# Low parts of the Strassen weight sums in the FFN: moved from the Vector engine to GpSimd, with the ring's semaphore counts merged

A Trainium2 kernel in raw Bass, reviewed for correctness before it was run.

## The reference

~~~python
import jax, jax.numpy as jnp
from jax import lax
import numpy as np
D_MODEL = 1024
BATCH = 1
SEQ = 512
DEPTH = 2
CHUNK = 64
LEFT_CHUNKS = 8
BAND = LEFT_CHUNKS + 1
N_HEADS = 16
HEAD_DIM = D_MODEL // N_HEADS
D_ATT = N_HEADS * HEAD_DIM
REL_CLIP = 128
N_REL = 2 * REL_CLIP + 1
D_RNN = ((4 * D_MODEL // 3 + 127) // 128) * 128
RNN_BLOCKS = 16
RNN_BLOCK_DIM = D_RNN // RNN_BLOCKS
CONV_WIDTH = 4
LRU_C = 8.0
D_FF = ((8 * D_MODEL // 3 + 127) // 128) * 128
EPS = 1e-6
IN_SPLITS = (D_RNN, 2 * D_RNN, 2 * D_RNN + D_ATT, 2 * D_RNN + 2 * D_ATT,
             2 * D_RNN + 3 * D_ATT, 2 * D_RNN + 3 * D_ATT + D_MODEL)
D_IN = 2 * D_RNN + 3 * D_ATT + 2 * D_MODEL
kernel_name = "hybrid_rglru_chunkattn_macaron"
def rms_norm(x, g):
    xf = x.astype(jnp.float32)
    ms = jnp.mean(xf * xf, axis=-1, keepdims=True)
    return (xf * lax.rsqrt(ms + EPS) * g.astype(jnp.float32)).astype(x.dtype)
def swiglu(h, w_gate, w_up, w_down):
    return (jax.nn.silu(h @ w_gate) * (h @ w_up)) @ w_down
def causal_depthwise_conv(x, w, b):
    S = x.shape[1]
    xp = jnp.pad(x, ((0, 0), (CONV_WIDTH - 1, 0), (0, 0)))
    out = b
    for j in range(CONV_WIDTH):
        out = out + xp[:, j:j + S] * w[j]
    return out
def block_diag_linear(x, w, b):
    B, S, _ = x.shape
    xb = x.reshape(B, S, RNN_BLOCKS, RNN_BLOCK_DIM)
    return jnp.einsum('bshi,hij->bshj', xb, w).reshape(B, S, D_RNN) + b
def rg_lru(x, w_a, b_a, w_x, b_x, lam):
    r = jax.nn.sigmoid(block_diag_linear(x, w_a, b_a).astype(jnp.float32))
    i = jax.nn.sigmoid(block_diag_linear(x, w_x, b_x).astype(jnp.float32))
    log_a = -LRU_C * r * jax.nn.softplus(-lam.astype(jnp.float32))
    a = jnp.exp(log_a)
    inp = jnp.sqrt(-jnp.expm1(2.0 * log_a)) * (i * x.astype(jnp.float32))
    def combine(left, right):
        a_l, b_l = left
        a_r, b_r = right
        return a_l * a_r, a_r * b_l + b_r
    _, h = lax.associative_scan(combine, (a, inp), axis=1)
    return h.astype(x.dtype)
def rel_bias_index():
    q_pos = np.arange(CHUNK)[:, None]
    k_pos = np.arange(BAND * CHUNK)[None, :] - LEFT_CHUNKS * CHUNK
    return np.clip(q_pos - k_pos, -REL_CLIP, REL_CLIP) + REL_CLIP
def chunked_attention(q, k, v, rel_table):
    B, S, H, Dh = q.shape
    N = S // CHUNK
    qc = q.reshape(B, N, CHUNK, H, Dh)
    pad = ((0, 0), (LEFT_CHUNKS, 0), (0, 0), (0, 0), (0, 0))
    kp = jnp.pad(k.reshape(B, N, CHUNK, H, Dh), pad)
    vp = jnp.pad(v.reshape(B, N, CHUNK, H, Dh), pad)
    band_idx = np.arange(N)[:, None] + np.arange(BAND)[None, :]
    kb = kp[:, band_idx].reshape(B, N, BAND * CHUNK, H, Dh)
    vb = vp[:, band_idx].reshape(B, N, BAND * CHUNK, H, Dh)
    valid = np.repeat(band_idx >= LEFT_CHUNKS, CHUNK, axis=1)
    bias = rel_table.astype(jnp.float32)[:, rel_bias_index()]
    s = jnp.einsum('bnqhd,bnkhd->bhnqk', qc, kb).astype(jnp.float32) * (HEAD_DIM ** -0.5)
    s = s + bias[None, :, None]
    s = jnp.where(valid[None, None, :, None, :], s, -1e30)
    p = jax.nn.softmax(s, axis=-1).astype(v.dtype)
    o = jnp.einsum('bhnqk,bnkhd->bnqhd', p, vb)
    return o.reshape(B, S, H * Dh)
def setup_inputs(seed: int = 0) -> dict:
    key = jax.random.key(seed)
    ks = jax.random.split(key, 32)
    nrm = lambda k, shape, scale: jax.random.normal(k, shape, jnp.float32) * scale
    gain = lambda k, shape: 1.0 + 0.02 * jax.random.normal(k, shape, jnp.float32)
    u = jax.random.uniform(ks[9], (DEPTH, D_RNN), jnp.float32, minval=0.9, maxval=0.999)
    a0 = u ** (1.0 / LRU_C)
    return {
        "x": nrm(ks[0], (BATCH, SEQ, D_MODEL), 1.0),
        "norm_ffn1": gain(ks[1], (DEPTH, D_MODEL)),
        "ffn1_w_gate": nrm(ks[2], (DEPTH, D_MODEL, D_FF), D_MODEL ** -0.5),
        "ffn1_w_up": nrm(ks[3], (DEPTH, D_MODEL, D_FF), D_MODEL ** -0.5),
        "ffn1_w_down": nrm(ks[4], (DEPTH, D_FF, D_MODEL), D_FF ** -0.5),
        "norm_mix": gain(ks[5], (DEPTH, D_MODEL)),
        "w_in": nrm(ks[6], (DEPTH, D_MODEL, D_IN), D_MODEL ** -0.5),
        "gate_bias": nrm(ks[7], (DEPTH, 2 * D_MODEL), 0.01),
        "conv_w": nrm(ks[8], (DEPTH, CONV_WIDTH, D_RNN), CONV_WIDTH ** -0.5),
        "conv_b": nrm(ks[10], (DEPTH, D_RNN), 0.01),
        "rg_w_a": nrm(ks[11], (DEPTH, RNN_BLOCKS, RNN_BLOCK_DIM, RNN_BLOCK_DIM), RNN_BLOCK_DIM ** -0.5),
        "rg_b_a": nrm(ks[12], (DEPTH, D_RNN), 0.01),
        "rg_w_x": nrm(ks[13], (DEPTH, RNN_BLOCKS, RNN_BLOCK_DIM, RNN_BLOCK_DIM), RNN_BLOCK_DIM ** -0.5),
        "rg_b_x": nrm(ks[14], (DEPTH, D_RNN), 0.01),
        "rg_lambda": jnp.log(a0) - jnp.log1p(-a0),
        "w_up_a": nrm(ks[15], (DEPTH, D_RNN, D_MODEL), D_RNN ** -0.5),
        "q_gain": gain(ks[16], (DEPTH, HEAD_DIM)),
        "k_gain": gain(ks[17], (DEPTH, HEAD_DIM)),
        "rel_table": nrm(ks[18], (DEPTH, N_HEADS, N_REL), 0.1),
        "w_up_b": nrm(ks[19], (DEPTH, D_ATT, D_MODEL), D_ATT ** -0.5),
        "w_out": nrm(ks[20], (DEPTH, D_MODEL, D_MODEL), D_MODEL ** -0.5),
        "norm_ffn2": gain(ks[21], (DEPTH, D_MODEL)),
        "ffn2_w_gate": nrm(ks[22], (DEPTH, D_MODEL, D_FF), D_MODEL ** -0.5),
        "ffn2_w_up": nrm(ks[23], (DEPTH, D_MODEL, D_FF), D_MODEL ** -0.5),
        "ffn2_w_down": nrm(ks[24], (DEPTH, D_FF, D_MODEL), D_FF ** -0.5),
    }
def reference(x, norm_ffn1, ffn1_w_gate, ffn1_w_up, ffn1_w_down, norm_mix, w_in, gate_bias,
              conv_w, conv_b, rg_w_a, rg_b_a, rg_w_x, rg_b_x, rg_lambda, w_up_a,
              q_gain, k_gain, rel_table, w_up_b, w_out,
              norm_ffn2, ffn2_w_gate, ffn2_w_up, ffn2_w_down):
    B, S, _ = x.shape
    for l in range(DEPTH):
        x = x + 0.5 * swiglu(rms_norm(x, norm_ffn1[l]), ffn1_w_gate[l], ffn1_w_up[l], ffn1_w_down[l])
        h = rms_norm(x, norm_mix[l])
        proj = h @ w_in[l]
        xr, yr, q, k, v, g_a, g_b = jnp.split(proj, IN_SPLITS, axis=-1)
        hr = rg_lru(causal_depthwise_conv(xr, conv_w[l], conv_b[l]),
                    rg_w_a[l], rg_b_a[l], rg_w_x[l], rg_b_x[l], rg_lambda[l])
        y_a = (jax.nn.gelu(yr) * hr) @ w_up_a[l]
        qh = rms_norm(q.reshape(B, S, N_HEADS, HEAD_DIM), q_gain[l])
        kh = rms_norm(k.reshape(B, S, N_HEADS, HEAD_DIM), k_gain[l])
        vh = v.reshape(B, S, N_HEADS, HEAD_DIM)
        y_b = chunked_attention(qh, kh, vh, rel_table[l]) @ w_up_b[l]
        gates = jnp.concatenate([g_a, g_b], axis=-1) + gate_bias[l]
        gate_a = jax.nn.sigmoid(gates[..., :D_MODEL])
        gate_b = jax.nn.sigmoid(gates[..., D_MODEL:])
        x = x + (gate_a * y_a + gate_b * y_b) @ w_out[l]
        x = x + 0.5 * swiglu(rms_norm(x, norm_ffn2[l]), ffn2_w_gate[l], ffn2_w_up[l], ffn2_w_down[l])
    return x
_drawn_inputs = setup_inputs
def setup_inputs(seed=0):
    import zlib
    import numpy as np
    out = dict(_drawn_inputs(seed))
    spreads = {}
    factors = {'norm_ffn1': 4.392,
     'norm_mix': 5.79,
     'gate_bias': 8.0,
     'rg_b_a': 23.293,
     'rg_b_x': 8.0,
     'q_gain': 8.0,
     'k_gain': 8.0,
     'rel_table': 7.362,
     'norm_ffn2': 4.984,
     'conv_b': 3.129}
    for name, (base, spread) in spreads.items():
        noise = np.random.default_rng([zlib.crc32(name.encode()), seed]).standard_normal(out[name].shape)
        drawn = base * np.exp(spread * noise) if base else spread * noise
        out[name] = __import__('jax').numpy.asarray(drawn.astype(out[name].dtype))
    for name, factor in factors.items():
        out[name] = (out[name] * factor).astype(out[name].dtype)
    return out
~~~

## The kernel before

This version passed the check below.

Parts that the change does not touch are left out, as marked.

~~~python
from contextlib import ExitStack
import numpy as np
import concourse.bass as bass
from concourse import mybir
F32, F32R = mybir.dt.float32, mybir.dt.float32r
ACT, ALU = mybir.ActivationFunctionType, mybir.AluOpType
P = 128
D, S, DEPTH = 1024, 512, 2
HEADS, HD, CHUNK = 16, 64, 64
REL_CLIP, CONV, LRU_C, EPS = 128, 4, 8.0, 1e-6
RNN = ((4 * D // 3 + P - 1) // P) * P
RB = RNN // 16
FF = ((8 * D // 3 + P - 1) // P) * P
KD, KR, KF, KS = D // P, RNN // P, FF // P, S // P
PAIR = 2 * P
TURNS = FF // PAIR
SLOTS, AHEAD = 4, 3
HALF = S // 2
FIRST = 2
UNITS = (KF - FIRST) // 4
PARTS = 7
RING_A11, RING_S2, RING_A12, RING_S1, RING_S3, RING_S4, RING_A22 = range(PARTS)
T1, T2, T3, T4 = range(4)
GATE_BANKS = (0, 1, 2, 6, 0, 1, 2)
UP_BANKS = ((4, 5), (3, 7))
IDLE_TURNS = (16, 4)
CW = 4 * PAIR
XR0, YR0, Q0 = 0, RNN, 2 * RNN
K0, V0, G0 = Q0 + D, Q0 + 2 * D, Q0 + 3 * D
NB = RNN // RB
REST, MAIN = P - RB, KR
GROUPS = [[0, 1], [2, 3], [4, 5, 11], [6, 7, 12, 13], [8, 14, 9, 15, 10]]
GATED = [b for group in GROUPS for b in group]
HELD = 4
ORDER = np.concatenate([np.r_[t * RB:(t + 1) * RB, MAIN * RB + t * REST:MAIN * RB + (t + 1) * REST] for t in range(KR)])
# ... lines 36 to 51 left out
UP_A = [G11A, G11A, G11B, G11B]
XR_CHUNKS = (KR // 2) * len(G8) + 1
UNIT_CHUNKS = PARTS + 4
FFN_CHUNKS = 4 + UNITS * UNIT_CHUNKS + (KD // 2) * len(G22)
MIX_CHUNKS = 2 * XR_CHUNKS + len(GROUPS) + sum(map(len, UP_A)) + 2 * KD + 2 * KD + KD + KD + KD
CHUNKS = 2 * FFN_CHUNKS + MIX_CHUNKS
def ring_at(l, f):
    return l * CHUNKS + f * (FFN_CHUNKS + MIX_CHUNKS)
PAR, NPAR = {}, 0
# ... lines 61 to 64 left out
RELW = 2 * REL_CLIP + 1
RELPAD = 3 * P - 1
RELROW = 5 * P
SCRATCH = 2048
LINE = 512
SMALL_END = 190
TURNED = [(0, KS * P, (0,)), (KS * P, KS * P, (1, 3)), (2 * KS * P, 2 * P, (2,))]
LATE, EARLY = (2, 3), (1, 0)
ENDS = [(0, KD // 2), (KD // 2, KD - 2), (KD - 2, KD - 1), (KD - 1, KD)]
BANDS_HELD = 3
X_PARTS = [(0, 2), (2, 4), (4, 8)]
HALF_LN2 = 0.5 * float(np.log(2.0))
TINY = 1e-37
# ... lines 78 to 97 left out
def trunk(nc, x_in, w_gate1, w_up1, w_down1, w_in, rg_band, w_up_a, w_up_b, w_out, w_gate2, w_up2, w_down2,
          params, rel_rev, first_gain, out):
    rel_rows = nc.dram_tensor("rel_rows", (DEPTH * HEADS, RELROW), F32)
    rel_band = nc.dram_tensor("rel_band", (DEPTH * HEADS, P, S), F32)
    ctx = ExitStack()
    with ctx:
        def sb(name, shape, dt=F32):
            return ctx.enter_context(nc.sbuf_tensor(name, shape, dt))
        def views(*parts):
            made = []
            with ExitStack() as scope:
                for n, (name, shape, dt) in enumerate(parts):
                    made.append(scope.enter_context(nc.sbuf_tensor(name, shape, dt)))
            return made
        def sem(name):
            return ctx.enter_context(nc.semaphore(name))
# ... lines 114 to 135 left out
        R = KR * S
# ... lines 137 to 157 left out
        TRI, N = P * (KS * (KS + 1) // 2), KD * S
# ... lines 159 to 171 left out
        ps = ctx.enter_context(nc.psum_tensor("ps", [P, 8, S], F32))
# ... lines 173 to 197 left out
        counted = {
            "hi_made": hi_made, "lo_made": lo_made, "chunk_begun": chunk_begun, "for_act": for_act,
            "silu_made": silu_made, "for_dve": for_dve, "square_made": square_made, "square_used": square_used, "square_split": square_split, "norm_hi": norm_hi, "norm_split": norm_split,
             "u_split": u_split, "gate_made": gate_made,
            "rstd_made": rstd_made,
            "to_split": to_split, "split_hi": split_hi, "split_lo": split_lo, "conv_begun": conv_begun,
            "conv_step": conv_step, "gated": gated, "tanh_made": tanh_made, "logs_made": logs_made,
            "diff_made": diff_made, "drive_made": drive_made, "scan_step": scan_step, "soft_step": soft_step,
            "lam_exp": lam_exp, "decay_made": decay_made, "gelu_made": gelu_made, "qk_made": qk_made,
            "qk_rstd": qk_rstd, "scored": scored, "exp_made": exp_made, "inv_made": inv_made,
            "late_prob": late_prob, "early_prob": early_prob, "heads_out": heads_out,
            "gb_made": gb_made, "gb_act": gb_act, "ga_act": ga_act, "col_turned": col_turned, "xr_scaled": xr_scaled,
            "band_masked": band_masked, "par_loaded": par_loaded,
            **{f"turned{e}": turned[e] for e in range(2)},
            **{f"bank_read{b}": bank_read[b] for b in range(8)},
            **{f"raw_loaded{s}": raw_loaded[s] for s in range(SLOTS)},
            **{f"band_loaded{n}": band_loaded[n] for n in range(BANDS_HELD)}}
        product, sum_made, sum_lo = sem("product"), sem("sum_made"), sem("sum_lo")
        held_loaded = [sem(f"held_loaded{n}") for n in range(4)]
        gate_scaled = sem("gate_scaled")
        t_step, t_made, t_high, t_split = sem("t_step"), sem("t_made"), sem("t_high"), sem("t_split")
        counted.update({"product": product, "sum_made": sum_made, "sum_lo": sum_lo, "gate_scaled": gate_scaled,
                        "t_step": t_step, "t_made": t_made, "t_high": t_high,
                        "t_split": t_split, **{f"held_loaded{n}": held_loaded[n] for n in range(4)}})
        par_free, gain_loaded = sem("par_free"), sem("gain_loaded")
        x_loaded = [sem(f"x_loaded{n}") for n in range(2 * len(X_PARTS))]
        rel_loaded, rel_padded, rel_stored, consts_made = (
            sem("rel_loaded"), sem("rel_padded"), sem("rel_stored"), sem("consts_made"))
        out_made, out_stored = [sem(f"out_made{h}") for h in range(2)], sem("out_stored")
        end_turned = [sem(f"end_turned{h}") for h in range(2)]
        def end_block(n, c):
            if c == 0:
                return ps[:, n * KS // 2:(n + 1) * KS // 2, :]
            a, b = ENDS[c]
            return ps[:, 2 * (c - 1) + n, 0:KS // 2 * (b - a) * P].rearrange("p (t w) -> p t w", t=KS // 2)
        STARTS = {"lo_made": SLOTS}
        def counts(**starts):
            return Counts(counted, {**STARTS, **starts})
        def mix_bank(n):
            return 2 + n % 6
        def laid(kind, *banks):
            return {(kind, t): b for t, b in enumerate(banks)}
        BANK = {**laid("xr", 2, 3, 4, 5, 2, 3, 4, 5, 2, 3, 4), **laid("gate", *[6, 7, 0, 1] * (NB // 2)),
                **laid("yr", 5, 2, 7, 6, 3, 4, 5, 2, 7, 6, 3), **laid("g", 4, 5, 6, 7, 2, 3, 4, 5),
                **laid("ua", 6, 7, 2, 3, 4, 5, 6, 7), **laid("qk", *[mix_bank(n) for n in range(2 * KD)])}
        V_BANKS = [4, 5, 2, 3, 6, 4, 5, 7]
        UB_T, OUT_T = 0, KD
        def x_bank(t):
            return KD // 2 + t % (KD // 2)
        TURN_BANK, OUT_BANK, GB_BANK = ((4, 5), (1, 3), (4, 5)), 6, 7
# ... lines 248 to 253 left out
        def _(sp):
            C = counts()
            place = [0]
            lows = [SLOTS]
            low_of_slot = [0] * SLOTS
            def load(src, shape, held=P, low=None):
                s = place[0] % SLOTS
                place[0] += 1
                if low_of_slot[s]:
                    sp.wait_ge(lo_made, low_of_slot[s])
                if low is None:
                    lows[0] += 1
# ... lines 266 to 268 left out
                dst = raw[0:held, s, 0:n].rearrange("p (a b) -> p a b", a=shape[0])
                sp.dma_start(dst, src).then_inc(raw_loaded[s], 16)
            def rows(w, kt):
                return w.rearrange("l (k p) n -> p (l k) n", p=P)
# ... lines 273 to 277 left out
            def ffn(w_gate, w_up, w_down, l, f, behind_first=None):
                g_, u_ = rows(w_gate, KD), rows(w_up, KD)
                if behind_first:
                    for w, (a, b), parts in ((g_, G8[0], (0, 1)), (u_, G8[0], (2,)), (g_, G8[1], ()), (u_, G8[1], ())):
                        load(w[:, bass.ds(l * KD + a, b - a), 0:PAIR], (b - a, PAIR))
                        for part in parts:
                            behind_first(part)
                else:
                    for w in (g_, u_):
                        for a, b in G8:
                            load(w[:, bass.ds(l * KD + a, b - a), 0:PAIR], (b - a, PAIR))
                def held(n, dst, j, g):
                    a, b = G8[g]
                    sp.dma_start(dst.rearrange("p (a b) -> p a b", a=b - a),
                                 g_[:, bass.ds(l * KD + a, b - a), j * PAIR:(j + 1) * PAIR]
                                 ).then_inc(held_loaded[n], 16)
                for unit in range(UNITS):
                    j = 1 + 2 * unit
                    if unit:
                        sp.wait_ge(sum_lo, ((2 * l + f) * UNITS + unit) * 4)
                        sp.wait_ge(lo_made, lows[0] - 4)
                    else:
                        sp.wait_ge(chunk_begun, AHEAD + ring_at(l, f) + (2 if behind_first else 1))
                    held(1, w_a21[:, :], j + 1, 0)
                    held(2, w_a22[:, :], j + 1, 1)
                    held(0, w_a11[:, :], j, 0)
                    held(3, w_a12, j, 1)
                    lows[0] += 3
                    for n in (j, j + 1):
                        for a, b in G8:
                            load(u_[:, bass.ds(l * KD + a, b - a), n * PAIR:(n + 1) * PAIR], (b - a, PAIR))
                pairs(w_down, KF, l, 0, KD // 2, G22)
            def u_moves(l, b):
                slot = (b - MAIN) % HELD
                sp.wait_ge(u_split, l * KR + pieces(b)[-1][0] + 1)
                if b - MAIN >= HELD:
                    sp.wait_ge(for_act, KD + gates_through(l, b - HELD))
                for t, first, last, to in pieces(b):
                    sp.dma_start(block_u[slot][to:to + last - first, :, :].bitcast(F32),
                                 u_parts[first:last, :, t, :].bitcast(F32)).then_inc(u_moved[slot], 16)
            def gates_move(l, b):
                sp.wait_ge(gate_made, gates_through(l, b))
                for t, first_row, last_row, to in pieces(b):
                    sp.dma_start(i_and_r[first_row:last_row, :, t, :],
                                 block_gates[(b - MAIN) % 2][to:to + last_row - first_row, :, :]
                                 ).then_inc(gates_moved[(b - MAIN) % 2], 16)
            def x_in_tiles(part):
                x_t = x_in.rearrange("b (t p) d -> p (b t) d", p=P)
                at = slice(X_PARTS[part][0] * P, X_PARTS[part][1] * P)
                for n in range(2):
                    toks = slice(n * KS // 2, (n + 1) * KS // 2)
                    sp.dma_start(x_tok[:, toks, at], x_t[:, toks, at]).then_inc(x_loaded[2 * part + n], 16)
            for l in range(DEPTH):
                final = l == DEPTH - 1
                if l:
                    sp.wait_ge(par_free, l)
                    sp.dma_start(par[:, :].rearrange("p (a n) -> p a n", a=1),
                                 params.rearrange("l p n -> p l n")[:, bass.ds(l, 1), :]).then_inc(par_loaded, 16)
# ... lines 336 to 338 left out
                def gate_weights(n):
                    first = 2 * RB * sum(len(group) for group in GROUPS[:n])
                    last = first + 2 * RB * len(GROUPS[n])
                    load(bands[:, bass.ds(l, 1), first:last], (1, last - first), RB)
                def half_pair(base, j, g):
                    a, b = G8[g]
                    load(win[:, bass.ds(l * KD + a, b - a), base + j * PAIR:base + (j + 1) * PAIR], (b - a, PAIR))
                def last_tile(base):
                    load(win[:, bass.ds(l * KD, KD), base + (KR - 1) * P:base + KR * P], (KD, P))
                pairs(w_in, KD, l, XR0, 3, G8)
# ... lines 349 to 377 left out
                pairs(w_in, KD, l, Q0, KD, G8)
                sp.wait_ge(band_masked, C.next(band_masked))
                sp.wait_ge(rel_stored, 32)
                def band_of(head):
                    n = head % BANDS_HELD
# ... lines 383 to 392 left out
                for t in range(KD + 1):
# ... lines 394 to 397 left out
                    if t >= 2:
                        sp.wait_ge(exp_made, C.next(exp_made, 2 * KS))
                        for head in range(BANDS_HELD + 2 * (t - 2), min(BANDS_HELD + 2 * (t - 1), HEADS)):
                            band_of(head)
# ... lines 402 to 410 left out
            for c, (a, b) in enumerate(ENDS):
                for n in range(2):
                    sp.wait_ge(out_made[n], c + 1)
                    sp.dma_start(out_t[:, n * half:(n + 1) * half, a * P:b * P],
                                 y_tok[:, n * half:(n + 1) * half, a * P:b * P]).then_inc(out_stored, 16)
            sp.wait_ge(out_stored, 2 * len(ENDS) * 16)
        @block.gpsimd
        def _(pool):
            C = counts()
            nc.gpsimd.memset(soft[:, 0, :], 0.0).then_inc(lo_made, SLOTS)
            nc.gpsimd.memset(soft[:, 1, :], 0.0).then_inc(square_used, 2)
            nc.gpsimd.memset(ident[:, :], 0.0).then_inc(consts_made, 1)
# ... lines 423 to 430 left out
            pool.wait_ge(consts_made, 5)
            ring, place = [0], [0]
            def lo(src):
                s = ring[0] % SLOTS
                ring[0] += 1
                pool.wait_ge(hi_made, ring[0])
                nc.gpsimd.tensor_tensor(wlo[:, s, :], src, whi[:, s, :].bitcast(F32), ALU.subtract
                                        ).then_inc(lo_made, 1)
            def plain(n):
                for _ in range(n):
                    lo(raw[:, place[0] % SLOTS, :])
                    place[0] += 1
            def ffn():
                plain(4)
                for unit in range(UNITS):
                    base = ring[0]
                    lo(w_a11[:, :])
                    ring[0] = base + RING_A12
                    lo(w_a12)
                    ring[0] = base + RING_A22
                    lo(w_a22[:, :])
                    plain(4)
                plain((KD // 2) * len(G22))
            for l in range(DEPTH):
                ffn()
                plain(MIX_CHUNKS)
                ffn()
        @block.scalar
        def _(act):
            C = counts()
            place, at = [0], [0]
            def ring(n=1):
                for _ in range(n):
                    s = place[0] % SLOTS
                    place[0] += 1
                    act.wait_ge(raw_loaded[s], C.next(raw_loaded[s], 16))
                    rounded(raw[:, s, :])
            def rounded(src):
                s = at[0] % SLOTS
                at[0] += 1
                act.wait_ge(chunk_begun, C.next(chunk_begun))
                nc.scalar.activation(whi[:, s, :], src, ACT.Copy).then_inc(hi_made, C.made(hi_made))
            def rounded_held(n, src):
                act.wait_ge(held_loaded[n], C.next(held_loaded[n], 16))
                rounded(src)
            def rounded_sum(base, n, src):
                act.wait_ge(sum_made, base + n)
                rounded(src)
            def col(name, j=0):
                return par[:, PAR[name] + j:PAR[name] + j + 1]
            def hi_of(dst, src):
                act.wait_ge(to_split, C.next(to_split))
                nc.scalar.activation(dst, src, ACT.Copy).then_inc(split_hi, C.made(split_hi))
            def squared(t, src):
                act.wait_ge(square_used, C.next(square_used))
                nc.scalar.activation(square[:, t % 2, :], src, ACT.Square).then_inc(square_made, C.made(square_made))
            def summed(ahead):
                C.step(square_used, ahead)
# ... lines 489 to 493 left out
            def rstd_from(b, rstd=rstd):
# ... lines 495 to 499 left out
                nc.scalar.activation(rstd, rstd, ACT.Exp, scale=-0.5).then_inc(rstd_made, C.made(rstd_made))
            def high(t, src, gain):
                nc.scalar.activation(h_hi[:, t, :], src, ACT.Identity, scale=gain).then_inc(split_hi, C.made(split_hi))
            def renewed(t, b, gain):
                C.step(bank_read[b])
# ... lines 505 to 507 left out
            def ffn(gains, ends=False, first=None, behind=None, ahead=2):
# ... lines 509 to 535 left out
                for unit in range(UNITS):
                    last = unit == UNITS - 1
                    rounded_sum(sums, 1, w_s1[:, :])
                    act.wait_ge(product, C.next(product))
                    nc.scalar.activation(s1, ps[:, GATE_BANKS[0], :], ACT.Copy
                                         ).then_inc(bank_read[GATE_BANKS[0]], C.made(bank_read[GATE_BANKS[0]]))
# ... lines 542 to 545 left out
                    rounded_sum(sums, 4, w_s2[:, :])
                    act.wait_ge(gate_scaled, C.next(gate_scaled))
                    silu(slice(0, 2), slice(0, HALF))
                    rounded_held(2, w_a22[:, :])
                    ring()
                    act.wait_ge(gate_scaled, C.next(gate_scaled))
                    silu(slice(2, 4), slice(HALF, S))
                    ring()
                    act.wait_ge(gate_scaled, C.next(gate_scaled))
                    silu(slice(0, 2), slice(HALF, S))
                    ring()
                    act.wait_ge(gate_scaled, C.next(gate_scaled))
                    silu(slice(2, 4), slice(0, HALF))
                    ring()
# ... lines 560 to 564 left out
                    if not last:
                        rounded_held(0, w_a11[:, :])
                        rounded_sum(sums, 2, w_s2[:, :])
                        rounded_held(3, w_a12)
                act.wait_ge(product, C.now(product))
                act_high(6)
                ring()
# ... lines 572 to 850 left out
        def _(dve):
            C = counts(square_used=2)
            def col(name, j=0):
                return par[:, PAR[name] + j:PAR[name] + j + 1]
            def lo_of(dst, src, hi):
                dve.wait_ge(split_hi, C.next(split_hi))
                nc.vector.tensor_tensor(dst, src, hi.bitcast(F32), ALU.subtract).then_inc(split_lo, C.made(split_lo))
            def added(t):
                dve.wait_ge(square_made, C.next(square_made, 2 if t == 1 else 1))
                if t > 1:
                    dve.wait_ge(square_used, C.now(square_used))
                nc.vector.tensor_tensor(square[:, t % 2, :], square[:, t % 2, :], square[:, (t + 1) % 2, :], ALU.add
                                        ).then_inc(square_used, C.made(square_used))
            def low(t, src, gain):
                dve.wait_ge(split_hi, C.next(split_hi))
                nc.vector.scalar_tensor_tensor(h_lo[:, t, :], src, gain, h_hi[:, t, :].bitcast(F32), ALU.mult,
                                               ALU.subtract).then_inc(split_lo, C.made(split_lo))
            def summed(t):
                if t >= 2:
# ... lines 870 to 873 left out
            def sum_low():
                C.step(square_used)
                dve.wait_ge(norm_hi, C.next(norm_hi))
                nc.vector.scalar_tensor_tensor(square_lo[:, 0, :], square[:, 1, :], 1.0,
                                               square_hi[:, 0, :].bitcast(F32), ALU.mult, ALU.subtract
                                               ).then_inc(norm_split, C.made(norm_split))
            def renewed(t, gain):
                if t >= 1:
                    low(t - 1, x[:, t - 1, :], gain(t - 1))
                if t == KD - 1:
                    low(t, x[:, t, :], gain(t))
                summed(t)
            def lo_sum(c, src):
                dve.wait_ge(hi_made, c + 1)
                nc.vector.tensor_tensor(wlo[:, c % SLOTS, :], src, whi[:, c % SLOTS, :].bitcast(F32), ALU.subtract
                                        ).then_inc(sum_lo, C.made(sum_lo))
            def tees(gain):
                for t in range(KD):
                    nc.vector.tensor_scalar(hx[:, t, :], x[:, t, :], gain(t), None, ALU.mult
                                            ).then_inc(t_step, C.made(t_step))
                dve.wait_ge(t_step, C.now(t_step))
                b11, b12 = hx[:, 0:KD // 2, 0:HALF], hx[:, 0:KD // 2, HALF:S]
                b21, b22 = hx[:, KD // 2:KD, 0:HALF], hx[:, KD // 2:KD, HALF:S]
                nc.vector.tensor_tensor(tf[:, T3, :, :], b22, b12, ALU.subtract).then_inc(t_made, C.made(t_made))
                dve.wait_ge(t_made, C.now(t_made))
                nc.vector.tensor_tensor(tf[:, T2, :, :], tf[:, T3, :, :], b11, ALU.add
                                        ).then_inc(t_made, C.made(t_made))
                nc.vector.tensor_tensor(tf[:, T1, :, :], b12, b11, ALU.subtract).then_inc(t_made, C.made(t_made))
                dve.wait_ge(t_made, C.now(t_made))
                nc.vector.tensor_tensor(tf[:, T4, :, :], b21, tf[:, T2, :, :], ALU.subtract
                                        ).then_inc(t_made, C.made(t_made))
                t_low(T2, 2)
# ... lines 906 to 909 left out
            def ffn(l, f, gain, ends=False, behind=None):
                def halved(part):
                    return part.rearrange("p (m n) -> p m n", m=2)
                def sums_held(unit):
                    for n in (1, 2, 0):
                        dve.wait_ge(held_loaded[n], C.next(held_loaded[n], 16))
                    nc.vector.tensor_tensor(w_s1[:, :], w_a21[:, :], w_a22[:, :], ALU.add
                                            ).then_inc(sum_made, C.made(sum_made))
                    dve.wait_ge(sum_made, C.now(sum_made))
                    nc.vector.tensor_tensor(w_s2[:, :], w_s1[:, :], w_a11[:, :], ALU.subtract
                                            ).then_inc(sum_made, C.made(sum_made))
                def third_sum():
                    nc.vector.tensor_tensor(w_a21[:, :], w_a11[:, :], w_a21[:, :], ALU.subtract
                                            ).then_inc(sum_made, C.made(sum_made))
                def up_scaled(m, t, b):
                    dve.wait_ge(for_dve, C.next(for_dve))
# ... lines 926 to 932 left out
                def act_low(first, last):
                    for t in range(first, last):
                        lo_of(act_lo[:, t, :], act_raw[:, t, :], act_hi[:, t, :])
                base = ring_at(l, f) + 4
                for m in range(2):
                    dve.wait_ge(for_dve, C.next(for_dve))
                    nc.vector.tensor_tensor(gates4[:, m, :], ps[:, m, :], rstd, ALU.mult
                                            ).then_inc(bank_read[m], C.made(bank_read[m]))
                t_low(T1, 3)
                sums_held(0)
                t_low(T3, 1)
                third_sum()
                lo_sum(base + RING_S2, w_s2[:, :])
                t_low(T4, 4)
                C.step(t_high, 4)
                for m in range(2):
                    up_scaled(m, m, 2 + m)
                for m in range(2):
                    up_gated(m, m, 2 + m, C.next(silu_made))
                for unit in range(UNITS):
                    last = unit == UNITS - 1
                    lo_sum(base + RING_S1, w_s1[:, :])
                    dve.wait_ge(held_loaded[3], C.next(held_loaded[3], 16))
                    nc.vector.tensor_tensor(w_s2[:, :], w_a12, w_s2[:, :], ALU.subtract
                                            ).then_inc(sum_made, C.made(sum_made))
                    lo_sum(base + RING_S3, w_a21[:, :])
                    p1, p6, p2, p5, p7, p3, p4 = GATE_BANKS
                    def added(dst, b, other):
                        return nc.vector.tensor_tensor(halved(dst) if dst is u2 or dst is u4 else dst,
                                                       halved(ps[:, b, :]), halved(other), ALU.add)
                    def scaled(tiles, toks):
                        nc.vector.tensor_tensor(gates4[:, tiles, toks], gates4[:, tiles, toks],
                                                square[:, 0:1, toks].to_broadcast([P, 2, HALF]), ALU.mult
                                                ).then_inc(gate_scaled, C.made(gate_scaled))
                    left, right = slice(0, HALF), slice(HALF, S)
                    first, second = slice(0, 2), slice(2, 4)
                    C.step(product)
                    dve.wait_ge(product, C.next(product))
                    dve.wait_ge(bank_read[p1], C.next(bank_read[p1]))
                    added(u2, p6, s1).then_inc(bank_read[p6], C.made(bank_read[p6]))
                    lo_sum(base + RING_S4, w_s2[:, :])
                    dve.wait_ge(product, C.next(product))
                    added(gates4[:, first, left], p2, s1).then_inc(bank_read[p2], C.made(bank_read[p2]))
                    dve.wait_ge(bank_read[p2], C.now(bank_read[p2]))
                    scaled(first, left)
                    if (l, f, unit) == (0, 0, 0):
                        dve.wait_ge(rel_stored, 16)
                    dve.wait_ge(product, C.next(product))
                    added(u4, p5, u2).then_inc(bank_read[p5], C.made(bank_read[p5]))
                    dve.wait_ge(product, C.next(product))
                    dve.wait_ge(bank_read[p5], C.now(bank_read[p5]))
                    added(gates4[:, second, right], p7, u4)
                    added(u2, p7, u2).then_inc(bank_read[p7], C.made(bank_read[p7]))
                    dve.wait_ge(bank_read[p7], C.now(bank_read[p7]))
                    scaled(second, right)
                    dve.wait_ge(product, C.next(product))
                    added(gates4[:, first, right], p3, u4).then_inc(bank_read[p3], C.made(bank_read[p3]))
                    dve.wait_ge(bank_read[p3], C.now(bank_read[p3]))
                    scaled(first, right)
                    dve.wait_ge(product, C.next(product))
                    added(gates4[:, second, left], p4, u2).then_inc(bank_read[p4], C.made(bank_read[p4]))
                    dve.wait_ge(bank_read[p4], C.now(bank_read[p4]))
# ... lines 995 to 997 left out
                    if last:
                        act_low(0, 9)
                    else:
                        sums_held(unit + 1)
                        third_sum()
                    for n, banks in enumerate(UP_BANKS):
                        t = FIRST + 4 * unit + 2 * n
                        for m in range(2):
                            up_scaled(2 * n + m, t + m, banks[m])
                        for m in range(2):
                            up_gated(2 * n + m, t + m, banks[m], silus - 1 + n)
                        if n == 0:
                            if last:
                                act_low(9, 18)
                            else:
                                lo_sum(base + RING_S2, w_s2[:, :])
                act_low(18, KF)
                if behind:
                    behind()
                for t in range(KD):
                    dve.wait_ge(for_dve, C.next(for_dve))
                    nc.vector.scalar_tensor_tensor(x[:, t, :], ps[:, 4 + t % 4, :], 0.5, x[:, t, :], ALU.mult, ALU.add
                                                   ).then_inc(bank_read[4 + t % 4], C.made(bank_read[4 + t % 4]))
                    if ends:
                        for c in {KD - 3: (0, 1), KD - 1: (2, 3)}.get(t, ()):
                            a, b = ENDS[c]
                            dve.wait_ge(end_turned[1], c + 1)
                            nc.vector.tensor_copy(y_tok[:, KS // 2:KS, a * P:b * P], end_block(1, c)
                                                  ).then_inc(out_made[1], 1)
                    else:
                        dve.wait_ge(bank_read[4 + t % 4], C.now(bank_read[4 + t % 4]))
                        renewed(t, gain)
# ... lines 1030 to 1035 left out
            def squares_added(first, last):
                for t in range(first, last):
                    dve.wait_ge(square_made, C.next(square_made, 2 if t == 1 else 1))
                    if t > 1:
                        dve.wait_ge(square_used, C.now(square_used))
# ... lines 1041 to 1317 left out
                ffn(l, 1, lambda t: next_gain[:, t:t + 1], final)
        @block.tensor
        def _(pe):
            C = counts(square_used=2)
            place = [0]
            begun = [True]
            def chunk():
                s = place[0] % SLOTS
                place[0] += 1
                pe.wait_ge(lo_made, C.next(lo_made))
                begun[0] = False
                return s
            def sum_chunk(made):
                s = place[0] % SLOTS
                place[0] += 1
                pe.wait_ge(sum_lo, made)
                begun[0] = False
                return s
            def tile_product(b, w_hi, w_lo, x_hi, x_lo, start, stop):
                ins = pe.matmul(ps[:, b, :], w_hi, x_lo, start=start, stop=False)
                if not begun[0]:
                    ins.then_inc(chunk_begun, C.made(chunk_begun))
                    begun[0] = True
                pe.matmul(ps[:, b, :], w_hi, x_hi, start=False, stop=False)
                return pe.matmul(ps[:, b, :], w_lo, x_hi, start=False, stop=stop)
            def columns(s, at, m):
                return whi[:, s, at + m * P:at + (m + 1) * P], wlo[:, s, at + m * P:at + (m + 1) * P]
            gate_in = {}
            def bank_free(b):
                pe.wait_ge(bank_read[b], C.now(bank_read[b]))
                if b in gate_in:
                    pe.wait_ge(gate_made, gate_in.pop(b))
            def pair(groups, kt, banks, hi, lo, ready, wait, behind=None):
                for g, (a, z) in enumerate(groups):
                    s = chunk()
# ... lines 1353 to 1363 left out
                    if behind:
                        behind(g)
            def single(b, hi, lo, ready):
                s = chunk()
                bank_free(b)
# ... lines 1369 to 1416 left out
            def strassen():
                low, high = slice(0, KD // 2), slice(KD // 2, KD)
                left, right = slice(0, HALF), slice(HALF, S)
                def seventh(s, b, x_hi, x_lo):
                    pe.wait_ge(bank_read[b], C.now(bank_read[b]))
                    for m in range(2):
                        to = ps[:, b, m * HALF:(m + 1) * HALF]
                        for kk in range(KD // 2):
                            w_hi, w_lo = columns(s, kk * PAIR, m)
                            ins = pe.matmul(to, w_hi, x_lo[:, kk, :], start=m == kk == 0, stop=False)
                            if not begun[0]:
                                ins.then_inc(chunk_begun, C.made(chunk_begun))
                                begun[0] = True
                            pe.matmul(to, w_hi, x_hi[:, kk, :], start=False, stop=False)
                            ins = pe.matmul(to, w_lo, x_hi[:, kk, :], start=False,
                                            stop=m == 1 and kk == KD // 2 - 1)
                    ins.then_inc(product, C.made(product))
                    C.step(bank_read[b])
                def of_h(k, toks):
                    return h_hi[:, k, toks], h_lo[:, k, toks]
                def of_t(j, split):
                    pe.wait_ge(t_split, C.now(t_split) + split)
                    return t_hi[:, j, :, :], t_lo[:, j, :, :]
                sums = C.now(sum_lo)
                p1, p6, p2, p5, p7, p3, p4 = GATE_BANKS
                seventh(chunk(), p1, *of_h(low, left))
                seventh(sum_chunk(sums + 1), p6, *of_t(T2, 1))
                seventh(chunk(), p2, *of_h(high, left))
                seventh(sum_chunk(sums + 2), p5, *of_t(T1, 2))
                seventh(sum_chunk(sums + 3), p7, *of_t(T3, 3))
                seventh(sum_chunk(sums + 4), p3, *of_h(high, right))
                seventh(chunk(), p4, *of_t(T4, 4))
                C.step(sum_lo, 4)
            def ffn(ends=False, begins=False):
                C.step(rstd_made)
                if begins:
                    opened((0, 1), *G8[0], True)
                    x_turned(2)
                    opened((2, 3), *G8[0], False)
                    opened((0, 1), *G8[1], True)
                    opened((2, 3), *G8[1], False)
                else:
                    pair(G8, KD, (0, 1), h_hi, h_lo, for_dve, True)
                    pair(G8, KD, (2, 3), h_hi, h_lo, for_dve, False,
                         lambda g: g == 0 and summed(4))
                for unit in range(UNITS):
                    strassen()
                    for banks in UP_BANKS:
# ... lines 1465 to 1678 left out
def kernel(**inputs):
# ... lines 1680 to 1705 left out
    args = [nc.dram_tensor(n, v.shape, mybir.dt.from_np(v.dtype), kind="ExternalInput").ap()
            for n, v in arrays.items()]
    args.append(nc.dram_tensor("out", (1, S, D), F32, kind="ExternalOutput").ap())
# ... lines 1709 to 1711 left out
~~~

## The change

Each FFN unit runs seven Strassen products over weight chunks, and every chunk is split into a rounded high part and a low remainder. The four chunks that are sums of weights had their low parts made on VectorE under a separate semaphore, `sum_lo`. This version makes all seven low parts on GpSimd in ring order under `lo_made`. That frees VectorE, removes `sum_lo`, `lo_sum` and `sum_chunk`, and lets TensorE take every chunk through the same `chunk()`.

~~~diff
--- before.py
+++ after.py
@@ -211,13 +211,13 @@
             **{f"turned{e}": turned[e] for e in range(2)},
             **{f"bank_read{b}": bank_read[b] for b in range(8)},
             **{f"raw_loaded{s}": raw_loaded[s] for s in range(SLOTS)},
             **{f"band_loaded{n}": band_loaded[n] for n in range(BANDS_HELD)}}
-        product, sum_made, sum_lo = sem("product"), sem("sum_made"), sem("sum_lo")
+        product, sum_made = sem("product"), sem("sum_made")
         held_loaded = [sem(f"held_loaded{n}") for n in range(4)]
         gate_scaled = sem("gate_scaled")
         t_step, t_made, t_high, t_split = sem("t_step"), sem("t_made"), sem("t_high"), sem("t_split")
-        counted.update({"product": product, "sum_made": sum_made, "sum_lo": sum_lo, "gate_scaled": gate_scaled,
+        counted.update({"product": product, "sum_made": sum_made, "gate_scaled": gate_scaled,
                         "t_step": t_step, "t_made": t_made, "t_high": t_high,
                         "t_split": t_split, **{f"held_loaded{n}": held_loaded[n] for n in range(4)}})
         par_free, gain_loaded = sem("par_free"), sem("gain_loaded")
         x_loaded = [sem(f"x_loaded{n}") for n in range(2 * len(X_PARTS))]
@@ -293,17 +293,16 @@
                                  ).then_inc(held_loaded[n], 16)
                 for unit in range(UNITS):
                     j = 1 + 2 * unit
                     if unit:
-                        sp.wait_ge(sum_lo, ((2 * l + f) * UNITS + unit) * 4)
                         sp.wait_ge(lo_made, lows[0] - 4)
                     else:
                         sp.wait_ge(chunk_begun, AHEAD + ring_at(l, f) + (2 if behind_first else 1))
                     held(1, w_a21[:, :], j + 1, 0)
                     held(2, w_a22[:, :], j + 1, 1)
                     held(0, w_a11[:, :], j, 0)
                     held(3, w_a12, j, 1)
-                    lows[0] += 3
+                    lows[0] += PARTS
                     for n in (j, j + 1):
                         for a, b in G8:
                             load(u_[:, bass.ds(l * KD + a, b - a), n * PAIR:(n + 1) * PAIR], (b - a, PAIR))
                 pairs(w_down, KF, l, 0, KD // 2, G22)
@@ -442,13 +441,14 @@
                     place[0] += 1
             def ffn():
                 plain(4)
                 for unit in range(UNITS):
-                    base = ring[0]
                     lo(w_a11[:, :])
-                    ring[0] = base + RING_A12
+                    lo(w_s2[:, :])
                     lo(w_a12)
-                    ring[0] = base + RING_A22
+                    lo(w_s1[:, :])
+                    lo(w_a21[:, :])
+                    lo(w_s2[:, :])
                     lo(w_a22[:, :])
                     plain(4)
                 plain((KD // 2) * len(G22))
             for l in range(DEPTH):
@@ -882,12 +882,8 @@
                     low(t - 1, x[:, t - 1, :], gain(t - 1))
                 if t == KD - 1:
                     low(t, x[:, t, :], gain(t))
                 summed(t)
-            def lo_sum(c, src):
-                dve.wait_ge(hi_made, c + 1)
-                nc.vector.tensor_tensor(wlo[:, c % SLOTS, :], src, whi[:, c % SLOTS, :].bitcast(F32), ALU.subtract
-                                        ).then_inc(sum_lo, C.made(sum_lo))
             def tees(gain):
                 for t in range(KD):
                     nc.vector.tensor_scalar(hx[:, t, :], x[:, t, :], gain(t), None, ALU.mult
                                             ).then_inc(t_step, C.made(t_step))
@@ -941,22 +937,20 @@
                 t_low(T1, 3)
                 sums_held(0)
                 t_low(T3, 1)
                 third_sum()
-                lo_sum(base + RING_S2, w_s2[:, :])
                 t_low(T4, 4)
                 C.step(t_high, 4)
                 for m in range(2):
                     up_scaled(m, m, 2 + m)
                 for m in range(2):
                     up_gated(m, m, 2 + m, C.next(silu_made))
                 for unit in range(UNITS):
                     last = unit == UNITS - 1
-                    lo_sum(base + RING_S1, w_s1[:, :])
                     dve.wait_ge(held_loaded[3], C.next(held_loaded[3], 16))
+                    dve.wait_ge(lo_made, SLOTS + base + RING_S2 + 1)
                     nc.vector.tensor_tensor(w_s2[:, :], w_a12, w_s2[:, :], ALU.subtract
                                             ).then_inc(sum_made, C.made(sum_made))
-                    lo_sum(base + RING_S3, w_a21[:, :])
                     p1, p6, p2, p5, p7, p3, p4 = GATE_BANKS
                     def added(dst, b, other):
                         return nc.vector.tensor_tensor(halved(dst) if dst is u2 or dst is u4 else dst,
                                                        halved(ps[:, b, :]), halved(other), ALU.add)
@@ -969,9 +963,8 @@
                     C.step(product)
                     dve.wait_ge(product, C.next(product))
                     dve.wait_ge(bank_read[p1], C.next(bank_read[p1]))
                     added(u2, p6, s1).then_inc(bank_read[p6], C.made(bank_read[p6]))
-                    lo_sum(base + RING_S4, w_s2[:, :])
                     dve.wait_ge(product, C.next(product))
                     added(gates4[:, first, left], p2, s1).then_inc(bank_read[p2], C.made(bank_read[p2]))
                     dve.wait_ge(bank_read[p2], C.now(bank_read[p2]))
                     scaled(first, left)
@@ -1008,10 +1001,8 @@
                             up_gated(2 * n + m, t + m, banks[m], silus - 1 + n)
                         if n == 0:
                             if last:
                                 act_low(9, 18)
-                            else:
-                                lo_sum(base + RING_S2, w_s2[:, :])
                 act_low(18, KF)
                 if behind:
                     behind()
                 for t in range(KD):
@@ -1326,14 +1317,8 @@
                 place[0] += 1
                 pe.wait_ge(lo_made, C.next(lo_made))
                 begun[0] = False
                 return s
-            def sum_chunk(made):
-                s = place[0] % SLOTS
-                place[0] += 1
-                pe.wait_ge(sum_lo, made)
-                begun[0] = False
-                return s
             def tile_product(b, w_hi, w_lo, x_hi, x_lo, start, stop):
                 ins = pe.matmul(ps[:, b, :], w_hi, x_lo, start=start, stop=False)
                 if not begun[0]:
                     ins.then_inc(chunk_begun, C.made(chunk_begun))
@@ -1436,18 +1421,16 @@
                     return h_hi[:, k, toks], h_lo[:, k, toks]
                 def of_t(j, split):
                     pe.wait_ge(t_split, C.now(t_split) + split)
                     return t_hi[:, j, :, :], t_lo[:, j, :, :]
-                sums = C.now(sum_lo)
                 p1, p6, p2, p5, p7, p3, p4 = GATE_BANKS
                 seventh(chunk(), p1, *of_h(low, left))
-                seventh(sum_chunk(sums + 1), p6, *of_t(T2, 1))
+                seventh(chunk(), p6, *of_t(T2, 1))
                 seventh(chunk(), p2, *of_h(high, left))
-                seventh(sum_chunk(sums + 2), p5, *of_t(T1, 2))
-                seventh(sum_chunk(sums + 3), p7, *of_t(T3, 3))
-                seventh(sum_chunk(sums + 4), p3, *of_h(high, right))
+                seventh(chunk(), p5, *of_t(T1, 2))
+                seventh(chunk(), p7, *of_t(T3, 3))
+                seventh(chunk(), p3, *of_h(high, right))
                 seventh(chunk(), p4, *of_t(T4, 4))
-                C.step(sum_lo, 4)
             def ffn(ends=False, begins=False):
                 C.step(rstd_made)
                 if begins:
                     opened((0, 1), *G8[0], True)
~~~

## The check

The check is the build for the chip, then a run in the instruction-level simulator with its race detector on. The run must end, and the outputs must be finite and agree with the reference within bounds. The ways it can end:

A. it passes
B. a data race: two accesses to the same memory (SBUF, PSUM or DRAM) that nothing orders, a PSUM bank conflict among them
C. a semaphore race: a wait that different increments can meet, or an increment or clear that is not ordered with a wait and can change what the wait sees
D. deadlock or hang: instructions wait on each other for ever, whether the build finds the cycle, the simulator stops, or the run times out
E. NaN or inf turns up in an output or on the way
F. wrong values: finite, but they differ from the reference by more than the check allows
G. a read of memory that was never written or still holds another tile's data, or an access out of bounds
H. the build refuses the kernel: no space, an operand or instruction that the hardware rules do not allow, or a check of the builder such as low-precision accumulation
I. the chip stops the program with an error

## The review, before the run

**Ring order and counts.** The part order is A11, S2, A12, S1, S3, S4, A22. Pool now issues `w_a11, w_s2, w_a12, w_s1, w_a21, w_s2, w_a22`. `strassen` takes seven `chunk()`s for p1, p6, p2, p5, p7, p3, p4, and the visible ACT order matches.

After ring chunk c, `lo_made` is SLOTS + c + 1, because the opening memset adds SLOTS and every chunk now adds one. TensorE's `C.next(lo_made)` starts at SLOTS and steps once per chunk, so the two agree. A unit is 7 + 4 = `UNIT_CHUNKS` = 11 and there are 5 units. Pool's total per FFN equals `FFN_CHUNKS`, so `ring_at` stays a valid absolute index.

**SP.** `lows[0] += PARTS` replaces 3. Before a later unit with base B, `lows[0] - 4` is SLOTS + B - 4. That value is reached when chunk B - 5, the previous unit's A22, is done. All seven Pool reads of the held and sum buffers are then over, so dropping the `sum_lo` wait is sound. The raw slots use SLOTS + c + 1 of their last occupant, which is also consistent.

**`w_s2`, the riskiest buffer.** It holds S2 and is then overwritten in place by S4, now while another engine reads it. `dve.wait_ge(lo_made, SLOTS + base + RING_S2 + 1)` is exactly the completion of S2's low part. That part waited on `hi_made`, so ACT's read is covered too. The same chain (`sum_made`, ACT, `hi_made`, Pool) gives VectorE completion of its own earlier write of S2.

The next unit's S2 overwrites S4 only after VectorE has waited for the seventh product. TensorE issues that product only after all seven low parts. `base` must advance by 11 in lines not shown; the old `lo_sum` slot index at the top of the loop already needed that.

**`w_s1`, `w_a21`, `w_a12`, `w_a11`, `w_a22`.**
- `w_s1` is rewritten in `sums_held(unit + 1)`, after the seventh product and after `held_loaded`.
- `w_a21` and the others are reloaded by DMA behind the A22 wait.
- VectorE's S4 read of `w_a12` is ordered through `sum_made`, ACT, Pool and SP.
- At unit 0 of a later FFN, `chunk_begun` carries the order through TensorE.

**`wlo` slots.** Pool waits for `hi_made` of chunk c. ACT waited for `chunk_begun`, so TensorE is done with chunk c - 4. One writer per slot is simpler than the former two.

**Deadlock.** S4 needs S2's low part, which needs S2's high part, which needs chunk c - 3 begun. For a later unit that chunk is the third up chunk of the previous unit. None of these depends on S4. The old code at the same point waited for the high part of S1, which is later in ACT order, so the new ACT requirement is weaker. Pool's in-order waits on A12, S1 and S3 need only sums made before S4. SP's up loads wait for the previous unit's up chunks, which come earlier in Pool order.

**Lost incidental waits.** VectorE no longer waits on `hi_made` for S1, S3 and S4.
- `u2` still follows `bank_read[p1]`, so the `s1` copy is visible.
- `gates4` reuse follows the `silu_made` waits of the previous unit.
- `u4` has its explicit `rel_stored` wait.
- `act_low` follows the seventh product.

**Operands and numerics.** GpSimd touches only SBUF here, in the same form already used for `w_a11`. The subtraction has the same operands and dtypes. GpSimd is about half VectorE's speed for a two-input op (Trainium skill, GPSIMD Engine Reference), which costs time and not correctness.

**Least trust.** The hidden lines: another use of `lo_made` with an old absolute count, a leftover `sum_lo`, or a buffer aliased to `w_s1` or `w_s2` that relied on VectorE program order. Writes after the seventh product are covered whichever buffer they alias.

Chances: A 89%, B 4%, C 1%, D 3%, E 0.5%, F 1%, G 0.5%, H 0.9%, I 0.1%.

Forecast: A

## The result

The version failed with a data race.

~~~text
RaceCondition: Single-core race (core 0)
WRITE(gates4) without proper synchronization with prior op READ(gates4) which is DVE instruction #47, but this WRITE is only synchronized with DVE instructions through #46.
Prior Instruction I-5867 : DVE TensorTensor wait:S[bank_read2]>=1 out=[dt.float32@act_raw_set:[[11264, 128], [1, 512]]] in=[dt.float32@act_raw_set:[[11264, 128], [1, 512]], dt.float32@gates4_set:[[2048, 128], [1, 512]]] op=AluOpType.mult  update:S[to_split]++1
Current Instruction I-5878 : DVE TensorTensor wait:S[product]>=3 out=[dt.float32@gates4_set:[[2048, 128], [512, 2], [1, 256]]] in=[dt.float32@ps_set+1024:[[4096, 128], [1, 512]], dt.float32@rstd_mix_set:[[512, 128], [1, 512]]] op=AluOpType.add  update:S[bank_read2]++1
~~~

## The repair

A later version passed the same check. Against the failing version:

~~~diff
--- before.py
+++ after.py
@@ -959,18 +959,19 @@
                                                 square[:, 0:1, toks].to_broadcast([P, 2, HALF]), ALU.mult
                                                 ).then_inc(gate_scaled, C.made(gate_scaled))
                     left, right = slice(0, HALF), slice(HALF, S)
                     first, second = slice(0, 2), slice(2, 4)
                     C.step(product)
                     dve.wait_ge(product, C.next(product))
                     dve.wait_ge(bank_read[p1], C.next(bank_read[p1]))
                     added(u2, p6, s1).then_inc(bank_read[p6], C.made(bank_read[p6]))
                     dve.wait_ge(product, C.next(product))
+                    dve.wait_ge(to_split, C.now(to_split))
                     added(gates4[:, first, left], p2, s1).then_inc(bank_read[p2], C.made(bank_read[p2]))
                     dve.wait_ge(bank_read[p2], C.now(bank_read[p2]))
                     scaled(first, left)
                     if (l, f, unit) == (0, 0, 0):
                         dve.wait_ge(rel_stored, 16)
                     dve.wait_ge(product, C.next(product))
                     added(u4, p5, u2).then_inc(bank_read[p5], C.made(bank_read[p5]))
                     dve.wait_ge(product, C.next(product))
                     dve.wait_ge(bank_read[p5], C.now(bank_read[p5]))
~~~

## Why

The race is between two VectorE instructions on `gates4`: an earlier read and a later write. The reader is the prologue call `up_gated(m, m, 2 + m, C.next(silu_made))` with m = 0. The tool shows it waiting on `bank_read2`, reading 512 columns of `gates4` from offset 0, writing `act_raw` and incrementing `to_split`. The writer is `added(gates4[:, first, left], p2, s1)`. Its PSUM operand `ps_set+1024` is bank 2, which is p2, and it increments `bank_read2`.

The trip can be counted. In unit 0 of the first FFN, `C.step(product)` takes the count to 1, and the two `C.next(product)` waits are for 2 and 3. The message shows `product>=3`, so this is the first unit of the first FFN.

The checker does not take VectorE program order as completion. The vector program itself waits on its own increments in many places, for example `dve.wait_ge(t_made, C.now(t_made))`. In the printed vector program nothing waits on `to_split` before the p2 write.

Before the change, `lo_sum(base + RING_S4, w_s2[:, :])` stood directly in front of that write and held `dve.wait_ge(hi_made, c + 1)`. That wait carried the missing order:

- The high part of S4 is made by `rounded_sum(sums, 4, w_s2[:, :])`, where ScalarE waits for the fourth `sum_made`.
- VectorE posts that increment with `nc.vector.tensor_tensor(w_s2[:, :], w_a12, w_s2[:, :], ALU.subtract`, issued after both prologue `up_gated` calls.
- Seeing the S4 rounding therefore told VectorE that its own instructions up to the S4 subtraction had finished, the `gates4` reads included.

The change deleted that call. The waits that remain reach less far. `product` up to 3 needs the chunks A11, S2 and A12 and, through `pe.wait_ge(bank_read[b], C.now(bank_read[b]))`, the earlier reads of banks 0, 1 and 2, the last of which is `up_scaled(0, 0, 2)`, issued before the first `up_gated`. `bank_read[p1]` follows a ScalarE copy that comes after the S1 rounding. The new `lo_made` wait covers S2. S1 and S2 are both made in `sums_held(0)`, before `up_scaled` and `up_gated`.

The bound #46 fits `up_scaled(1, 1, 3)`, if the second `up_gated` waits on bank 3 as the first waits on bank 2. The message itself numbers the first `up_gated` #47, the next instruction. The bodies of these helpers are not printed, so what #46 is remains an inference.

By its arguments, the second `up_gated` should read tile 1, which the same write covers, so it was exposed too. Unit 0 of each later FFN has the same shape. In later units the readers of tiles 0 and 1 are followed by more `up_scaled` and `up_gated` calls, whose self-waits would cover them. The tool stopped at the first case, so none of this was reported.

The repair adds one line, `dve.wait_ge(to_split, C.now(to_split))`, before the p2 write. `to_split` is the semaphore the reader increments. Its current count includes both prologue calls, so the write cannot start until those reads are complete. That is a real ordering and not a silenced check. It did not block the passing run; the increment that the tool shows comes from an earlier VectorE instruction. The repair has no other line, and the later version passed.

The evidence does not settle whether values would have differed, since the run ended at the race.

## On a chip

Only the checker is shown to object, and harm on a chip is not shown. The Trainium skill's page "VectorE: DVE Perf Modes" measures stale same-engine reads after a write and says one intervening VectorE op removes them; it measures no write after a read between two instructions. Here the code places the second `up_gated`, the S4 subtraction and the `u2` addition between the read and the write, so damage looks unlikely, but no run settles it.

## The review in hindsight

The review looked in the right place, under "Lost incidental waits", and observed that VectorE no longer waits on `hi_made` for S1, S3 and S4. The step that went wrong is "`gates4` reuse follows the `silu_made` waits of the previous unit."

Two things were assumed there. `silu_made` is ScalarE's signal that lets `up_gated` begin, so it says nothing about when VectorE's own read of `gates4` has finished. And unit 0 has no previous unit: its readers are the prologue `up_gated` calls, with no later `up_scaled` wait behind them.

The body of `up_gated` is left out, so its exact operands and its `to_split` increment could not be read. The chain that was removed was printed, though: the S4 subtraction's `sum_made`, `rounded_sum(sums, 4, w_s2[:, :])`, then `hi_made` in `lo_sum`. Following it would have shown that the deleted wait confirmed VectorE instructions up to the S4 subtraction. It would also have shown that the remaining printed waits before the p2 write stop short of the prologue's `up_gated` calls: the sums they reach are made before `up_scaled`, and the third product's bank wait reaches `up_scaled(0, 0, 2)`.

Race received 4%. The caution about something that "relied on VectorE program order" came close, but named `w_s1` and `w_s2` aliases and not `gates4`.

## What to carry to other kernels

When a change deletes an instruction together with its wait, work out which earlier instructions that wait proved complete, including those of the waiting engine itself through a round trip over another engine. Then check each buffer written after the deleted spot against what the remaining waits still prove. Do this separately for the first trip of a loop, where the earlier readers sit in the prologue. The race detector here reported a write after a read on the same engine, VectorE, where no semaphore wait proved the read complete.
